# A change to a kernel

A Trainium2 kernel in raw Bass. Each change is traced through the code before it is run; then its result is given, and at the end why.

## The inputs

From the reference program:

~~~python
D_MODEL = 1024
BATCH = 1
SEQ = 256
DEPTH = 1
CHUNK = 64
Q_BLOCK = 128
HEAD_DIM = 64
D_MIX = D_MODEL
SB_HEADS = 8
SB_WIDTH = SB_HEADS * HEAD_DIM
RW_WIDTH = D_MIX - SB_WIDTH
RW_HEADS = RW_WIDTH // HEAD_DIM
DECAY_LORA = 64
AAA_LORA = 64
GATE_LORA = 128
RW_PROJ = 3 * RW_WIDTH + DECAY_LORA + AAA_LORA + GATE_LORA
PROJ_WIDTH = 3 * SB_WIDTH + RW_PROJ
D_FF = 2816
FFN_HALF = 0.5
RMS_EPS = 1e-6
LNX_EPS = 64e-5
GRID_W = 64
CTX_LEN = 256
EPS = 1e-6
N_HEADS = 8
HEAD_DIM_2 = D_MODEL // 16
QK_W = N_HEADS * 2 * HEAD_DIM_2
V_W = N_HEADS * 2 * HEAD_DIM_2
ATTN_SCALE = HEAD_DIM_2 ** -0.5
ROT_FREQS = HEAD_DIM_2 // 4
ROPE_BASE = 10000.0
LAMBDA_STD = 0.1
F_GROUPS = 4
F_GROUP_DIM = D_MODEL // 8
F_W = F_GROUPS * F_GROUP_DIM
Q_OFF = 0
K_OFF = Q_OFF + QK_W
V_OFF = K_OFF + QK_W
F_OFF = V_OFF + V_W
GA_OFF = F_OFF + F_W
GF_OFF = GA_OFF + D_MODEL
PROJ_W = GF_OFF + D_MODEL
N_GROUPS = 4
EXPERTS_PER_GROUP = 4
N_EXPERTS = N_GROUPS * EXPERTS_PER_GROUP
def setup_inputs(seed=0):
    out = dict(first_inputs(seed))
    for name, value in second_inputs(seed + 1).items():
        if name != "x":
            out[name + "_2"] = value
    return out
def setup_inputs(seed=0):
    import zlib
    import numpy as np
    out = dict(_drawn_inputs(seed))
    spreads = {}
    factors = {'sb_q_norm': 3.624,
     'sb_k_norm': 3.914,
     'rw_w2': 5.597,
     'rw_a0': 3.681,
     'rw_k_k': 4.615,
     'rw_k_a': 3.308,
     'rw_ln_w': 3.91,
     'rw_ln_b': 8.0,
     'norm_ffn2': 3.319,
     'b_mod_2': 3.524,
     'norm1_g_2': 8.0,
     'norm2_g_2': 6.545,
     'lam_q1_2': 64.0,
     'lam_k1_2': 64.0,
     'lam_q2_2': 5.192,
     'lam_k2_2': 4.702,
     'subln_g_2': 8.0,
     'b_router_group_2': 8.0,
     'b_router_expert_2': 8.0,
     'final_g_2': 8.106}
    for name, (base, spread) in spreads.items():
        noise = np.random.default_rng([zlib.crc32(name.encode()), seed]).standard_normal(out[name].shape)
        drawn = base * np.exp(spread * noise) if base else spread * noise
        out[name] = __import__('jax').numpy.asarray(drawn.astype(out[name].dtype))
    for name, factor in factors.items():
        out[name] = (out[name] * factor).astype(out[name].dtype)
    return out
~~~

## The kernel

This version passes the check below. Parts that the changes do not touch are left out, as marked.

~~~python
from contextlib import ExitStack
import numpy as np
import concourse.bass as bass
from concourse import mybir
P = 128
F32 = mybir.dt.float32
F32R = mybir.dt.float32r
U32 = mybir.dt.uint32
ACT = mybir.ActivationFunctionType
ALU = mybir.AluOpType
AX_X = mybir.AxisListType.X
T = 256
TT = T // P
D = 1024
KT = D // P
# ... lines 16 to 30 left out
CONSTS = {}
# ... lines 32 to 35 left out
for _n, _w in (("ident", 128), ("eps", 2), ("ones", 128), ("dft_d", 256), ("dft_n", 1024), ("iota", 64), ("rev", 16), ("fold", 32), ("half", 2), ("neg_half", 2),
               ("causal", 384), ("head_mean", 128), ("neg_tri", 128), ("neg_ones", 128), ("causal_add", 384),
               ("levels", 6 * 64), ("strict", 64), ("incl", 64), ("cos", 256), ("sin", 256), ("eye_st", 64)):
    N_CONST = _columns(_n, _w)
# ... lines 40 to 76 left out
    put("iota", np.tile(np.arange(64), (P, 1)))
# ... lines 78 to 116 left out
def build(nc, a, out):
    ctx = ExitStack()
    with ctx:
# ... lines 120 to 151 left out
        for group, events in shared.items():
# ... lines 153 to 156 left out
        def S(name):
            group = base.get(name, (name, 0))[0]
            if group not in sems:
                sems[group] = ctx.enter_context(nc.semaphore(group))
            return sems[group]
        def W(name, n):
            before = base.get(name, (name, 0))[1]
            return S(name), n + before if before else n
        def sb(name, shape):
            return ctx.enter_context(nc.sbuf_tensor(name, shape, F32))
# ... lines 167 to 171 left out
        cst, cst_r = with_r("cst", [P, N_CONST])
# ... lines 173 to 175 left out
        gb, gb_r = with_r("gb", [P, 2, D])
# ... lines 177 to 180 left out
        ps = ctx.enter_context(nc.psum_tensor("ps", [P, 8, 512], F32))
        def C(name):
            at, n = CONSTS[name]
            return cst[:, at:at + n]
# ... lines 185 to 187 left out
        def A(blk, n=1024, off=0):
            return arena[:, blk * 1024 + off:blk * 1024 + off + n]
        def AR(blk, n=1024, off=0):
            return arena_r[:, blk * 1024 + off:blk * 1024 + off + n]
        def tiles(blk, k=4, n=T, off=0):
            return A(blk, k * n, off).rearrange("p (k n) -> p k n", k=k)
        ident, ones, head_mean = C("ident"), C("ones"), C("head_mean")
# ... lines 195 to 210 left out
        def hi(n):
            if N_GATES <= n < N_FO:
                if (n - N_GATES) % 2:
                    past = CONSTS["causal"][0] + P
# ... lines 215 to 249 left out
        N_FO = N_WIN2 + 22
        N_AO = N_FO + 2
# ... lines 252 to 311 left out
        ctx_h = A(2, 2048).rearrange("p (k n) -> p k n", k=KT)
# ... lines 313 to 324 left out
        four_hi, four_lo = (AR(j).rearrange("p (k n) -> p k n", k=4) for j in (13, 14))
        heads_hi, heads_lo, y_mix_hi, y_mix_lo = (AR(j, 2048).rearrange("p (k n) -> p k n", k=8)
                                                  for j in (23, 25, 2, 4))
        y_mix = A(4, 2048).rearrange("p (k n) -> p k n", k=8)
        gated = A(6, 2048).rearrange("p (t n) -> p t n", t=TT)
        SLOTS = 64
        past = CONSTS["causal"][0] + P
        row_f, zero_blk = cst[0:1, past:past + 1044], cst[:, past + 1044:past + 1172]
# ... lines 333 to 348 stand in the diff
        EPS_COL, LNX_COL = C("eps")[:, 0:1], C("eps")[:, 1:2]
        def banks(b0):
            return ps[:, b0:b0 + 2, :].rearrange("p b (f n) -> p (b f) n", f=2)
        gate_row = nc.dram_tensor("gate_row", (1, 2, D), F32, kind="Internal").ap()
        block = ctx.enter_context(nc.Block())
# ... lines 354 to 361 left out
        def _(sp):
            def load(n, src, it=None, per=0):
                if n >= RING:
                    sp.wait_ge(*W("w_used", at(n - RING + 1, it, per)))
                view = slot(n).rearrange("p (k n) -> p k n", k=src.shape[1])
                sp.dma_start(view, src).then_inc(S(f"w_in_slot{n % RING}"), 16)
            def c256(name, c):
                return w_cols[name][:, :, bass.ds(c * 256, 256)]
# ... lines 370 to 403 left out
            sp.wait_ge(*W("w_used", N_FO))
# ... lines 405 to 411 left out
            def expert_pair(e0, it, first=False):
                def load_expert(m, src):
                    if first and m < RING:
                        sp.wait_ge(*W("w_used", N_EXP + m - RING + 1))
                    elif first:
                        if m == RING:
                            sp.wait_ge(*W("y_mix_lo", 4))
                            sp.wait_ge(*W("w_used", N_EXP))
                    else:
                        sp.wait_ge(*W("w_used", it * PAIR + (N_EXP + m - PAIR + 1)))
# ... lines 422 to 433 left out
            sp.dma_start(gb[:, 0, :], a["rows"][:, 0:D].broadcast_to([P, D])).then_inc(S("final_gain"), 16)
# ... lines 435 to 445 left out
        def _(pool):
# ... lines 447 to 452 left out
            pool.wait_ge(*W("w_used", N_FFN1 + 3 * FFC))
# ... lines 454 to 458 left out
            for m in (inv_t, inv_tt):
                pool.tensor_copy(m, C("eye_st").unsqueeze(1).broadcast_to([P, 16, CH])).then_inc(S("inv_init"), 1)
            pool.wait_ge(*W("sb_expo", 4))
            for level in range(6):
                for t in range(TT):
# ... lines 464 to 466 left out
                    s8 = slice(8 * t, 8 * t + 8)
                    pool.tensor_tensor(level_a[level % 2][:, s8, :], ab_t[:, s8, :],
                                       C("levels")[:, level * CH:(level + 1) * CH].unsqueeze(1).broadcast_to(
                                           [P, 8, CH]), ALU.mult).then_inc(S("level_a"), 1)
            pool.wait_ge(*W("inv_x", 12))
            pool.memset(A(20, 2048), 0.0).then_inc(S("u_zero"), 1)
            pool.wait_ge(*W("mod_kept", 3))
            pool.wait_ge(*W("gate_bias", 64))
            for j in range(4):
# ... lines 476 to 485 stand in the diff
                pe.wait_ge(*W(f"w_in_slot{n % RING}", at(16 * (n // RING + 1), it, 16 * per // RING)))
            def split_weight(n, it=None, per=0):
                pe.wait_ge(*W("w_lo", at(n_split(n) + 1, it, per)))
            def mm(out_, lhsT, rhs, start=True, stop=True, group=False):
                return pe.matmul(out_, lhsT, rhs, start=start, stop=stop, skip_group_check=group)
            def norm_transposes(tag, b0=0, src=None):
                for t in range(TT):
                    pe.wait_ge(*W(tag + "_scaled", t + 1))
                    for k in range(KT):
                        m = pe.transpose(ps[:, b0 + k // 2, (k % 2) * T + t * P:(k % 2) * T + (t + 1) * P],
                                         (xn if src is None else src)[:, t, k * P:(k + 1) * P], ident)
# ... lines 497 to 501 left out
            def mm3(out_, w, h, start=True, stop=True, group=False):
                for i, j in ((0, 0), (1, 0), (0, 1)):
                    m = pe.matmul(out_, w[i], h[j], start=start and i + j == 0, stop=stop and j == 1,
                                  skip_group_check=group)
                return m
            def ffn(n0, tag):
                def half(n, bank, it, first=False):
# ... lines 509 to 516 left out
                    m.then_inc(S("w_used"), 1)
                def down(i, it=None):
# ... lines 519 to 531 left out
                    m.then_inc(S("w_used"), 1)
# ... lines 533 to 551 left out
            def out_rows(n0, c):
# ... lines 553 to 561 left out
                m.then_inc(S("w_used"), 1)
            def mod_part(i):
# ... lines 564 to 577 left out
                m.then_inc(S("w_used"), 1)
# ... lines 579 to 597 left out
            def project(j, token_major=False):
# ... lines 599 to 616 left out
                m.then_inc(S("w_used"), 1)
            lora_w, lora_a, lora_g = small_w["w2"], small_w["a2"], small_w["g2"]
            def four(b0, f, sem):
                for k in range(4):
                    m = f(ps[:, b0 + k // 2, (k % 2) * T:(k % 2 + 1) * T], k)
                    if k % 2:
                        m.then_inc(S(sem), 1)
# ... lines 624 to 647 left out
            def by_token(src, b0, sem):
                for t in range(TT):
                    for k in range(4):
                        m = pe.transpose(ps[:, b0 + t, k * P:(k + 1) * P], src[:, k, t * P:(t + 1) * P], ident)
                    m.then_inc(S(sem), 1)
# ... lines 653 to 670 left out
            def gram(src, t, b0, sem):
                for h in range(8):
# ... lines 673 to 676 left out
                    if h % 4 == 3:
                        m.then_inc(S(sem), 1)
# ... lines 679 to 688 left out
            def sb_scores(p):
# ... lines 690 to 697 left out
                for h in range(2):
                    rows_ = slice(h * HD, (h + 1) * HD)
                    m = mm(ps[:, 2 * g + h, 256:384], kn[rows_, p, P:T], q_sb[rows_, p, P:T], start=False,
                           group=True)
# ... lines 702 to 826 left out
            def product(j, group):
# ... lines 828 to 850 left out
                m.then_inc(S("w_used"), 1)
            def keys(j, c, sem):
# ... lines 853 to 859 left out
                m.then_inc(S(sem), 1)
# ... lines 861 to 880 left out
            def gate(h, f):
# ... lines 882 to 889 left out
                if f:
                    m.then_inc(S("w_used"), 1)
# ... lines 892 to 903 left out
            def values(h):
# ... lines 905 to 911 left out
                m.then_inc(S("att_o"), 1)
# ... lines 913 to 946 left out
            for c in range(2):
# ... lines 948 to 954 left out
                m.then_inc(S("w_used"), 1)
            for c in range(4):
# ... lines 957 to 965 left out
                m.then_inc(S("w_used"), 1)
            for c in range(4):
# ... lines 968 to 970 left out
                for f, t in last_first(c == 3, range(2)):
# ... lines 972 to 976 left out
                    if c == 3 and (f, t) == (1, 0):
                        m.then_inc(S("tile_0"), 1)
                        pe.wait_ge(*W("route_shift", 1))
                        mm(ps[:, 7, 0:20], ones, shift_sum).then_inc(S("route_bias"), 1)
                m.then_inc(S("w_used"), 1)
# ... lines 982 to 991 left out
            for t in range(TT):
                pe.wait_ge(*(W("n5_cols_v", 2) if t else W("n5_cols_a", 2)))
                for c in range(2):
                    for g in range(4):
                        m = mm(ps[32 * g:32 * g + 32, 2 * t, 0:P], w_gain[:, 4 * c + g, :],
                               x4_t[:, 4 * c + g, t * P:(t + 1) * P], start=c == 0, stop=c == 1, group=True)
                m.then_inc(S("logits_t"), 1)
            for t in range(TT):
                pe.wait_ge(*(W("logits_kept_v", 1) if t else W("logits_kept_a", 1)))
                m = mm(ps[:, 1, 32 * t:32 * t + 20], logits_t[:, t * P:(t + 1) * P], C("fold")[:, 0:20])
            m.then_inc(S("logits"), 1)
            pe.wait_ge(*W("x4_done", 4))
            for t in range(TT):
                for h in range(2):
                    m = mm(ps[:, 4 + 2 * t + h, :], ident, x[:, t, h * 512:(h + 1) * 512], stop=False, group=True)
            m.then_inc(S("gathered"), 1)
            pe.wait_ge(*W("chosen", 1))
            before = C("causal")[:, 0:P]
            sel = rt(4).rearrange("p (t e) -> p t e", t=TT)
            mm(ps[:, 1, 0:32], before, rt(4), stop=False)
            mm(ps[:, 1, 16:32], ones, sel[:, 0, :], start=False).then_inc(S("places"), 1)
            mm(ps[:, 0, 32:48], ones, sel[:, 0, :], stop=False)
            mm(ps[:, 0, 32:48], ones, sel[:, 1, :], start=False).then_inc(S("places"), 1)
# ... lines 1015 to 1024 stand in the diff
                sem, before = exp_loaded(m)
                pe.wait_ge(sem, i * 16 + (before + 16))
            def gather():
                for k in range(KT):
                    for t in range(TT):
                        m = mm(ps[:, 2 + k // 4, (k % 4) * P:(k % 4 + 1) * P], xn[:, t, k * P:(k + 1) * P],
                               pick[:, t, :], start=t == 0, stop=t == 1)
# ... lines 1032 to 1038 left out
            with pe.Fori(0, n_r * (E // 2)) as i:
                for w in range(2):
                    for c in range(2):
# ... lines 1042 to 1046 left out
                        for k in range(4):
                            for e in range(2):
                                m = mm(ps[e * SLOTS:(e + 1) * SLOTS, w, :],
                                       h_sel[:, 4 * c + k, e * SLOTS:(e + 1) * SLOTS], two[e][:, k, :],
                                       start=c == 0 and k == 0, stop=c == 1 and k == 3, group=True)
# ... lines 1052 to 1067 stand in the diff
                pe.wait_ge(*W("h_sel_a", i * 4 + 8))
                for c in range(2):
                    two = [exp_slot(8 + 2 * c + e).rearrange("p (k n) -> p k n", k=2) for e in range(2)]
                    for e in range(2):
                        expert_weight(8 + 2 * c + e, i)
                    for f in range(2):
                        for h in range(2):
                            for e in range(2):
                                m = mm(ps[e * SLOTS:(e + 1) * SLOTS, 2 + h, :],
                                       hs_t[:, 2 * c + f, e * SLOTS:(e + 1) * SLOTS],
                                       two[e][:, f, h * 512:(h + 1) * 512], start=c == 0 and f == 0,
                                       stop=c == 1 and f == 1, group=True)
                                if f == 1 and h == 1:
                                    m.then_inc(S("w_used"), 1)
                pe.wait_ge(*W("pick_t", i + 2))
            scatter(n_r * (E // 2), "moe_sum")
        @block.scalar
        def _(act):
            def f(out_, in_, func, **kw):
                return act.activation(out_, in_, func, **kw)
            def fetch(func):
                f(small[:, 70:71], EPS_COL, func)
            def norm(tag):
                for t in range(TT):
# ... lines 1092 to 1097 left out
                    f(rstd[:, t:t + 1], ssum[:, t:t + 1], ACT.Sqrt, scale=1.0 / D, bias=EPS_COL).then_inc(
                        S(tag + "_root"), 1)
            def norm_cols(tag, gain, shift=None, b0=0, c=1):
                for k in range(4, 8):
                    act.wait_ge(*W(tag + "_turned", k // 2 + 1))
                    f(hall[:, c, k, :], ps[:, b0 + k // 2, (k % 2) * T:(k % 2 + 1) * T], ACT.Identity,
                      scale=gain(k), bias=shift(k) if shift else 0.0).then_inc(S(tag + "_cols_a"), 1)
            def norm_cols_hi(tag, gain):
                for k in range(KT):
                    act.wait_ge(*W(tag + "_turned", k // 2 + 1))
                    f(h_hi[:, k, :], ps[:, 4 + k // 2, (k % 2) * T:(k % 2 + 1) * T], ACT.Copy,
                      scale=gain(k)).then_inc(S(tag + "_hi"), 1)
            def split(n, it=None, per=0):
                act.wait_ge(*W(f"w_in_slot{n % RING}", at(16 * (n // RING + 1), it, 16 * per // RING)))
                if N_GATES <= n < N_FO:
                    if n < N_GATES + 2:
                        act.wait_ge(*W("roped", 8))
                    else:
                        act.wait_ge(*W("w_used", n - 1))
                elif n_split(n) >= HI_RING and not N_FFN2 <= n < N_FFN2 + HI_RING and n != N_WIN2 + 2:
                    act.wait_ge(*W("w_used", at(n - HI_RING + 1, it, per)))
                f(hi(n), slot(n), ACT.Copy).then_inc(S("w_hi"), 1)
            early = CONSTS["ident"][1] + CONSTS["eps"][1]
            act.dma_start(vec[:, :], a["vectors"]).then_inc(S("vec_in"), 16)
            act.dma_start(cst[:, 0:early], a["consts"][:, 0:early]).then_inc(S("ident_in"), 16)
# ... lines 1123 to 1126 left out
            act.dma_start(cst[:, early:], a["consts"][:, early:]).then_inc(S("consts"), 16)
# ... lines 1128 to 1133 left out
            def ffn(n0, tag):
                def chunk(i, it=None):
                    act.wait_ge(*W("w_used", at(n0 + n_gate(i) + 1, it, 6)))
# ... lines 1137 to 1151 left out
            def high_in(j):
                n = N_WIN + j
                act.wait_ge(*W(f"w_in_slot{n % RING}", 16 * (n // RING + 1)))
                f(win_hi(j), cols(n), ACT.Copy).then_inc(S("win_hi"), 1)
# ... lines 1156 to 1166 left out
            def copy_out(j):
                act.wait_ge(*W("w_used", N_WIN + j + 1))
# ... lines 1169 to 1181 left out
                f(o, bank, ACT.Copy).then_inc(S("win_copied"), 1)
# ... lines 1183 to 1198 left out
            f(w_in_, cum, ACT.Exp, scale=-DECAY).then_inc(S("decays"), 1)
            f(w_inv, cum, ACT.Exp, scale=DECAY).then_inc(S("decays"), 1)
            act.wait_ge(*W("cum", 2))
            f(w_ex, sig_w, ACT.Exp, scale=-DECAY).then_inc(S("decays"), 1)
            act.wait_ge(*W("decays", 1))
            f(w_end, w_in_.rearrange("p k (c n) -> p k c n", n=CH)[:, :, :, CH - 1], ACT.Copy).then_inc(
# ... lines 1205 to 1209 left out
            for h in range(2):
                act.wait_ge(*W("lora_g", h + 1))
                f(g_rw[:, 2 * h:2 * h + 2, :], ps[:, 4 + h, :].rearrange("p (f n) -> p f n", f=2),
                  ACT.Copy).then_inc(S("g_copied"), 1)
# ... lines 1214 to 1217 left out
            f(sq, banks(6), ACT.Sqrt, scale=float(HD)).then_inc(S("kk_norm"), 1)
# ... lines 1219 to 1237 left out
            for t in range(TT):
                act.wait_ge(*W("b_turned", t + 1))
                f(b_tok[:, t, :], ps[:, 4 + t, :], ACT.Copy).then_inc(S("b_tok"), 1)
# ... lines 1241 to 1245 left out
            for t in range(TT):
                act.wait_ge(*W("k_turned", t + 1))
                f(k_tok[:, t, :], ps[:, 6 + t, :], ACT.Copy).then_inc(S("k_tok"), 1)
# ... lines 1249 to 1253 left out
            def sb_exp(p):
# ... lines 1255 to 1263 left out
                f(sb_e[g], sb_e[g], ACT.Exp, scale=-1.0).then_inc(S("sb_exp"), 1)
# ... lines 1265 to 1272 left out
            def keep_mod(b):
                act.wait_ge(*W("w_used", N_WMOD + 8 * (b + 1)))
                f(mod_rows[:, 512 * b:512 * (b + 1)], ps[:, 6 + b % 2, :], ACT.Copy).then_inc(S("mod_kept"), 1)
# ... lines 1276 to 1291 left out
            for level in range(1, 6):
                for t in range(TT):
# ... lines 1294 to 1298 left out
                    f(inv_x[:, 8 * t:8 * t + 8, :], ps[:, t, :].rearrange("p (i n) -> p i n", n=CH),
                      ACT.Copy).then_inc(S("x_kept"), 1)
            keep_mod(1)
            for c in range(NCH):
# ... lines 1303 to 1305 left out
                f(rhs_z[rows_, c % 2, :], ps[rows_, 0, :], ACT.Copy).then_inc(S("rhs_kept"), 1)
                act.wait_ge(*W("rec_y", c + 1))
                f(y_rw[:, :, c * CH:(c + 1) * CH], ps[:, 2 + c % 2, 0:256].rearrange("p (k n) -> p k n", k=4),
                  ACT.Copy).then_inc(S("y_kept"), 1)
# ... lines 1310 to 1324 left out
            act.dma_start(gb[:, :, :], gate_row[0].partition_broadcast(P)).then_inc(S("gates_kept"), 16)
# ... lines 1326 to 1335 left out
            def ctx_columns():
                act.wait_ge(*W("mod_cols", 3))
                act.wait_ge(*W("ctx_turned", 4))
                for k in range(4, 8):
                    f(ctx_h[:, k, :], ps[:, 4 + k // 2, (k % 2) * T:(k % 2 + 1) * T], ACT.Identity,
                      scale=mod(5, k), bias=mod(4, k)).then_inc(S("ctx_cols_a"), 1)
                act.wait_ge(*W("ctx_cols_v", 4))
                act.wait_ge(*W("ctx_cols_a", 4))
                f(both_hi[:, 0], ctx_h, ACT.Copy).then_inc(S("ctx_high"), 1)
            def ctx_keys(j):
                act.wait_ge(*W("ctx_part", j + 1))
                f(k_all[:, 2 * j:2 * j + 2, 0:T], ps[:, j, :].rearrange("p (f n) -> p f n", f=2), ACT.Copy).then_inc(
# ... lines 1348 to 1357 left out
            f(both_hi[:, 1], hall[:, 1], ACT.Copy).then_inc(S("n4_high"), 1)
# ... lines 1359 to 1361 left out
            def keep_product(j):
                act.wait_ge(*W("w_used", N_WIN2 + j + 1))
# ... lines 1364 to 1367 left out
                if j < 8:
                    if j >= 2:
                        act.wait_ge(*W("roped", j - 1))
                    f(rope_raw[j % 2], halves(3 + j) if j < 3 else ps[:, 6:8, T:2 * T] if j == 3 else halves(b0),
                      ACT.Copy).then_inc(S("w2_copied"), 1)
                elif j < 12:
                    f(v_all[:, :, (j - 8) * 256:(j - 7) * 256], banks(b0), ACT.Copy).then_inc(S("w2_copied"), 1)
                else:
                    o = f_t if j < 14 else ga if j < 18 else gf
                    first = 2 * ((j - 12) % 2 if j < 14 else (j - 14) % 4)
                    f(o[:, first:first + 2, :], halves(b0), ACT.Copy).then_inc(S("w2_copied"), 1)
# ... lines 1379 to 1391 left out
            def keep_head(h):
                act.wait_ge(*W("att_o", h + 1))
                f(heads[:, h, :], ps[:, 1, 0:T], ACT.Copy).then_inc(S("heads_kept"), 1)
# ... lines 1395 to 1401 left out
            for h in range(8):
# ... lines 1403 to 1410 left out
                for t in range(TT):
                    act.wait_ge(*W("att_turned", 2 * h + t + 1))
                    if h >= 2 and t == 0:
                        act.wait_ge(*W("att_o", h - 1))
                    f(att_t[h % 2][:, :, t * P:(t + 1) * P], ps[:, 2 + t, :].rearrange("p (k n) -> p k n", k=4),
                      ACT.Copy).then_inc(S("att_t"), 1)
# ... lines 1417 to 1422 left out
            for t in range(TT):
                for g in range(2):
                    act.wait_ge(*W("dft_1", 2 * t + g + 1))
                    f(dft_mid[:, t, 2 * g:2 * g + 2, :], halves(2 * t + g), ACT.Copy).then_inc(S("dft_mid"), 1)
# ... lines 1427 to 1430 left out
            for g in range(2):
# ... lines 1432 to 1434 left out
                f(four_t[:, 2 * g:2 * g + 2, :], halves(g), ACT.Copy).then_inc(S("four_t"), 1)
                act.wait_ge(*W("four_t", g + 1))
                f(four_hi[:, 2 * g:2 * g + 2, :], four_t[:, 2 * g:2 * g + 2, :], ACT.Copy).then_inc(S("four_hi"), 1)
# ... lines 1438 to 1441 left out
            for n in range(N_AO, N_O2):
                split(n)
                if n == N_AO:
                    for j in range(2):
                        s4 = slice(4 * j, 4 * j + 4)
                        act.wait_ge(*W("heads_normed", j + 1))
                        f(heads_hi[:, s4, :], heads[:, s4, :], ACT.Copy).then_inc(S("heads_hi"), 1)
            for c in range(4):
                s2 = slice(2 * c, 2 * c + 2)
# ... lines 1451 to 1456 stand in the diff
            for t in range(TT):
                act.wait_ge(*W("x4_done", 2 * t + 2))
                f(xn[:, t, :], x[:, t, :], ACT.Square, accum_out=ssum[:, t:t + 1]).then_inc(S("n5_ss"), 1)
                act.wait_ge(*W("n5_ss", t + 1))
                f(rstd[:, t:t + 1], ssum[:, t:t + 1], ACT.Sqrt, scale=1.0 / D, bias=EPS_COL).then_inc(
                    S("n5_root"), 1)
                if t == 0:
                    for c in range(2):
                        act.wait_ge(*W("n5_turned", c + 1))
                        f(x4_t[:, 4 * c:4 * c + 4, 0:P], ps[:, 4 + c, :].rearrange("p (k n) -> p k n", k=4),
                          ACT.Copy).then_inc(S("n5_cols_a"), 1)
            act.wait_ge(*W("logits_t", 1))
            f(logits_t[:, 0:P], ps[:, 0, 0:P], ACT.Copy).then_inc(S("logits_kept_a"), 1)
            for t in range(TT):
                act.wait_ge(*W("n5_inv", t + 1))
                f(xn[:, t, :].rearrange("q (c k p) -> q c k p", c=2, k=4),
                  x[:, t, :].rearrange("q (c p k) -> q c k p", c=2, k=4), ACT.Copy,
                  scale=rstd[:, t:t + 1]).then_inc(S("n5_scaled"), 1)
# ... lines 1475 to 1481 left out
            def select():
                for k in range(4, 8):
                    f(h_sel[:, k, :], ps[:, 3, (k - 4) * P:(k - 3) * P], ACT.Identity, scale=mod(3, k),
# ... lines 1485 to 1487 left out
            with act.Fori(0, n_r * (E // 2)) as i:
                act.wait_ge(*W("w_used", i * 12 + (N_EXP + 4)))
                f(by_twos(hs, "f p"), by_twos(ps[:, 0, :], "p f"), ACT.Silu).then_inc(S("hs_silu"), 1)
                act.wait_ge(*W("w_used", i * 12 + (N_EXP + 8)))
                act.wait_ge(*W("gathered", i * 2 + 5))
# ... lines 1493 to 1498 stand in the diff
                    n = 2 * h + t + 1
                    act.wait_ge(*W("moe_sum", n))
                    f(gated[:, t, h * 512:(h + 1) * 512], ps[:, 4 + 2 * t + h, :], ACT.Square,
                      accum_out=halves_ss[:, 2 * h + t:2 * h + t + 1]).then_inc(S("n6_ss"), 1)
                    act.wait_ge(*W("n6_ss", n))
                    if h == 0:
                        f(half_mean[:, t:t + 1], halves_ss[:, t:t + 1], ACT.Identity, scale=1.0 / D,
                          bias=EPS_COL).then_inc(S("n6_mean"), 1)
                    else:
                        act.wait_ge(*W("n6_mean", t + 1))
                        f(rstd[:, t:t + 1], halves_ss[:, 2 + t:3 + t], ACT.Sqrt, scale=1.0 / D,
                          bias=half_mean[:, t:t + 1]).then_inc(S("n6_root"), 1)
        @block.vector
        def _(v):
# ... lines 1513 to 1517 left out
            stt, ts, tt = v.scalar_tensor_tensor, v.tensor_scalar, v.tensor_tensor
            def norm_rows(tag):
                for t in range(TT):
# ... lines 1521 to 1526 left out
                    ts(o, src, rstd[:, t:t + 1], None, ALU.mult).then_inc(S(tag + "_scaled"), 1)
            def split(n, it=None, per=0):
                v.wait_ge(*W("w_hi", at(n_split(n) + 1, it, per)))
                tt(lo(n), slot(n), hi(n), ALU.subtract).then_inc(S("w_lo"), 1)
            def norm_cols_lo(tag, gain):
                for k in range(KT):
                    v.wait_ge(*W(tag + "_hi", (k // 2 + 1) * 2))
                    stt(h_lo[:, k, :], ps[:, 4 + k // 2, (k % 2) * T:(k % 2 + 1) * T], gain(k), h_hi[:, k, :],
                        ALU.mult, ALU.subtract).then_inc(S(tag + "_lo"), 1)
# ... lines 1536 to 1545 left out
            def add_rows(tag, used, scale):
                tile_0_of = {"x1_done": 1, "x2_done": 2, "x3_done": 3}
                for t in range(TT):
                    v.wait_ge(*(W("w_used", used) if t else W("tile_0", tile_0_of[tag])))
                    for h in range(2):
                        s = slice(h * 512, (h + 1) * 512)
                        stt(x[:, t, s], ps[:, 4 + 2 * t + h, :], scale, x[:, t, s], ALU.mult, ALU.add).then_inc(
                            S(tag), 1)
            def ffn(n0, tag):
                def chunk(i, it=None):
# ... lines 1556 to 1558 left out
                    v.wait_ge(*W("w_used", at(n0 + n_up(i) + 1, it, 6)))
                    v.wait_ge(*W(tag + "_silu", at(i + 1, it, 2)))
                    if i >= 2:
                        v.wait_ge(*W("w_used", at(n0 + n_down(i - 2) + 1, it, 6)))
# ... lines 1563 to 1569 left out
                    tt(h_low, h, h_high, ALU.subtract).then_inc(S(tag + "_hidden"), 1)
# ... lines 1571 to 1584 left out
            ts(mu_rest, vec[:, VEC_AT["rw_mu"][0]:VEC_AT["rw_mu"][0] + 14], -1.0, 1.0, ALU.mult, ALU.add).then_inc(
# ... lines 1586 to 1590 left out
            def mod_columns():
                for q, r, j, gain in ((0, 0, 0, None), (0, 1, 4, None), (1, 0, 1, "norm1_g_2"),
# ... lines 1593 to 1607 left out
                    if gain:
                        g0 = VEC_AT[gain][0]
                        link(m)
                        stt(c_, c_, 1.0, vec[:, g0:g0 + 8], ALU.add, ALU.mult).then_inc(S("mod_cols"), 1)
            def low_in(j):
                n = N_WIN + j
                v.wait_ge(*W("win_hi", j + 1))
                tt(lo_cols(n), slot(n).rearrange("p (k n) -> p k n", k=KT), win_hi(j), ALU.subtract).then_inc(S("win_lo_v"), 1)
# ... lines 1616 to 1621 left out
            ts(small[:, 20:21], V("sb_q_norm"), 0.125, None, ALU.mult).then_inc(S("q_gain"), 1)
# ... lines 1623 to 1639 left out
            tt(sig_w, cum, sig_w, ALU.subtract).then_inc(S("cum"), 1)
# ... lines 1641 to 1643 left out
            for k in range(4):
                ts(kk[:, k, :], xk[:, k, :], V("rw_k_k", k), None, ALU.mult).then_inc(S("kk_raw"), 1)
# ... lines 1646 to 1661 left out
            stt(kk, kk, 1.0, sq, ALU.mult, ALU.mult).then_inc(S("kk_unit"), 1)
# ... lines 1663 to 1671 left out
            v.wait_ge(*W("w_used", N_WIN + 3))
            for j, src, scale, w in ((0, kk, "neg_half", w_ex), (1, xr, "half", w_in_)):
                for q in range(2):
                    stt(arz[:, q, :, :, j, :].rearrange("p k c n -> p (k c) n"), chunks(src),
                        C(scale)[:, q:q + 1], chunks(w), ALU.mult, ALU.mult).then_inc(S("arz"), 1)
# ... lines 1677 to 1681 left out
            stt(bonus, banks(4), float(HD), xv, ALU.mult, ALU.mult).then_inc(S("bonus_v"), 1)
# ... lines 1683 to 1686 left out
            stt(q_sb, q_raw, small[:, 20:21], sb_sq_q, ALU.mult, ALU.mult).then_inc(S("q_ready"), 1)
            v.wait_ge(*W("arz", 4))
            for t in range(TT):
                v.wait_ge(*W("v_turned", t + 1))
                for q in range(2):
                    ts(vz[:, q, t, :], ps[:, 6 + t, :], C("half")[:, q:q + 1], None, ALU.mult).then_inc(
# ... lines 1693 to 1695 left out
            stt(kn, kn, V("sb_k_norm"), sb_sq_k, ALU.mult, ALU.mult).then_inc(S("kn"), 1)
            v.wait_ge(*W("w_end", 1))
            for sem, ab, rb, b0 in (("gram_b", ab_t, rb_t, 0), ("gram_k", ak_t, rk_t, 4)):
                for j in range(4):
                    v.wait_ge(*W(sem, j + 1))
                    src = ps[:, b0 + j, :].rearrange("p (i w n) -> p i w n", w=2, n=CH)
                    for w, o, mask in ((0, ab, "strict"), (1, rb, "incl")):
                        tt(o[:, 4 * j:4 * j + 4, :], src[:, :, w, :],
                           C(mask).unsqueeze(1).broadcast_to([P, 4, CH]), ALU.mult).then_inc(S(sem + "_masked"), 1)
# ... lines 1705 to 1810 left out
            tt(both_lo[:, 1], hall[:, 1], both_hi[:, 1], ALU.subtract).then_inc(S("n4_lo"), 1)
            l0 = VEC_AT["lam_q1_2"][0]
            tt(small[:, 34:36], vec[:, l0:l0 + 2], vec[:, l0 + 2:l0 + 4], ALU.mult).then_inc(S("lam_prod"), 1)
            ts(small[:, 44:45], V("subln_g_2"), 1.0 - LAM_INIT, None, ALU.mult).then_inc(S("head_gain"), 1)
            swap = list(range(16, 32)) + list(range(16))
            wide = lambda name: C(name).unsqueeze(1).broadcast_to([P, 2, T])
            for j in range(8):
# ... lines 1818 to 1825 left out
                if j < 4:
# ... lines 1827 to 1829 left out
                    v.sem_inc(S("roped"), 1)
                else:
# ... lines 1832 to 1834 left out
                    v.sem_inc(S("roped"), 1)
            for j in range(10, 15):
                split(N_WIN2 + j)
            def row_max(n):
# ... lines 1839 to 1842 left out
                ts(small[:, 28 + 2 * t:30 + 2 * t], mx, -HD ** -0.5, None, ALU.mult).then_inc(S("att_max"), 1)
            def combine(n):
# ... lines 1845 to 1854 left out
                stt(o, probs[n % 4][:, 1, :], s_[:, 1:2], o, ALU.mult, ALU.add).then_inc(S("att_a"), 1)
# ... lines 1856 to 1872 left out
            def four_rest(g):
                v.wait_ge(*W("four_hi", g + 1))
                tt(four_lo[:, 2 * g:2 * g + 2, :], four_t[:, 2 * g:2 * g + 2, :], four_hi[:, 2 * g:2 * g + 2, :],
                   ALU.subtract).then_inc(S("four_lo"), 1)
# ... lines 1877 to 1884 left out
            for j in range(2):
# ... lines 1886 to 1889 left out
                stt(ho, ho, small[:, 44:45], heads_rms[:, s4, :], ALU.mult, ALU.mult).then_inc(S("heads_normed"), 1)
# ... lines 1891 to 1893 left out
                tt(heads_lo[:, s4, :], ho, heads_hi[:, s4, :], ALU.subtract).then_inc(S("heads_lo"), 1)
            v.wait_ge(*W("gates_sig", 2))
            for c in range(2):
                v.wait_ge(*W("w_used", N_FO + c + 1))
# ... lines 1898 to 1901 left out
            for c in range(4):
# ... lines 1903 to 1905 left out
                v.wait_ge(*W("w_used", N_AO + c + 1))
# ... lines 1907 to 1910 left out
                tt(y_mix_lo[:, s2, :], y_mix[:, s2, :], y_mix_hi[:, s2, :], ALU.subtract).then_inc(
# ... lines 1912 to 1918 left out
            tt(shift_sum[0:1, :], shift_sum[0:1, :], row_f[:, 1024:1044], ALU.add).then_inc(S("route_shift"), 1)
            for t in range(TT):
                v.wait_ge(*(W("w_used", N_O2 + 4) if t else W("tile_0", 4)))
# ... lines 1922 to 1965 left out
            tt(r4(6), of_group, b4(r1(2)), ALU.subtract).then_inc(S("route_max"), 1)
# ... lines 1967 to 1994 left out
            e = step(tt(e44(16), rev44, b44(11), ALU.is_equal))
# ... lines 1996 to 2001 left out
            p = step(ts(rt(21), rt(4), 1.0, 1e6, ALU.subtract, ALU.mult))
# ... lines 2003 to 2006 left out
            tt(tab(pos_tab, 0), turned(rt(20)), turned(rt(21)), ALU.add).then_inc(S("tables"), 1)
            v.wait_ge(*W("tables", 1))
            def build_pick(i):
                for t in range(TT):
                    for e in range(2):
# ... lines 2012 to 2024 stand in the diff
                       ALU.add).then_inc(S("h_sel_v"), 1)
            build_pick(0)
            v.wait_ge(*W("places", 2))
            link(v.tensor_reduce(rt(22, 1), ps[:, 0, 32:48], AX_X, ALU.max))
            for r in range(1, 4):
                m = ts(rt(23, 4)[:, r:r + 1], rt(22, 1), float(SLOTS * r), None, ALU.is_gt)
            link(m)
            link(v.tensor_reduce(rt(22, 1), rt(23, 4)[:, 1:4], AX_X, ALU.add))
            link(ts(rt(22, 1), rt(22, 1), 1.0, None, ALU.add))
# ... lines 2034 to 2036 left out
            for r in range(1, 4):
                ts(tab(pos_tab, r), tab(pos_tab, 0), -float(SLOTS * r), None, ALU.add).then_inc(S("tables"), 1)
            ts(pos_tab[:, 128:136], C("iota")[:, 0:8], 0.0, None, ALU.mult).then_inc(S("tables"), 1)
# ... lines 2040 to 2044 left out
            link(ts(r1(18), r1(9), 1.0, None, ALU.add))
            link(tt(r1(17), r1(17), r1(18), ALU.mult))
            link(v.reciprocal(r1(17), r1(17)))
            link(tt(r1(18), r1(17), r1(9), ALU.mult))
            link(tt(r16(13), r16(13), b16(r1(17)), ALU.mult))
            link(tt(r16(16), r16(16), b16(r1(18)), ALU.mult))
            link(tt(rt(19), rt(13), rt(16), ALU.add))
            for r in range(4):
# ... lines 2053 to 2059 stand in the diff
                v.wait_ge(*W("w_used", i * 12 + (N_EXP + 8)))
                v.wait_ge(*W("hs_silu", i + 1))
                tt(by_twos(hs, "f p"), by_twos(hs, "f p"), by_twos(ps[:, 1, :], "p f"), ALU.mult).then_inc(S("hs"), 1)
                v.wait_ge(*W("gathered", i * 2 + 4))
                select()
# ... lines 2065 to 2076 stand in the diff
                link(v.reciprocal(rstd[:, t:t + 1], rstd[:, t:t + 1]))
                stt(xn[:, t, :].rearrange("p (b n) -> p b n", b=2), ps[:, 4 + 2 * t:6 + 2 * t, :], rstd[:, t:t + 1],
                    gb[:, 0, :].rearrange("p (b n) -> p b n", b=2), ALU.mult, ALU.mult).then_inc(S("final"), 1)
def kernel(**inputs):
# ... lines 2081 to 2093 left out
~~~

## The check

Each version is built for the chip and then run in the instruction-level simulator with its race detector on. The run must end, and the outputs must be finite and agree with the reference within bounds. A version can fail by a data race, a semaphore race, a deadlock, NaN or inf, wrong values, a read of memory that it has not written, or a refusal by the build. The simulator fills memory that was never written with NaN and refuses most reads of bytes that still belong to an earlier tile. The race detector takes semaphore waits and drains, with what follows from them, as order. Queue order serves between TensorE's matmuls and transposes, except in the row-tile case below; on another engine it does not order a compute instruction's write after an earlier compute instruction's read, whatever the distance. It also counts as data races, when nothing orders them, two engines on one PSUM bank and 32-partition quadrant, reads included; two matmuls from different row tiles of one tiling mode into one bank and quadrant; and two Pool instructions in which different Q7 cores both read or both write the same 16 partitions, the cores being counted from each operand's start partition. A wait on an engine's compute instruction covers its earlier compute instructions. Most reads of SBUF or PSUM bytes last written under another tensor's name are refused, padding included.

## Change 1, to the kernel above

~~~diff
--- before.py
+++ after.py
@@ -333,16 +333,19 @@
         w_route = cst[:, past + 1172:past + 1332].rearrange("p (k n) -> p k n", k=KT)
         logits_t = cst[:, past + 1332:past + 1588]
         w_gain = c_pad
-        w_shift, shift_sum = A(9, 160).rearrange("p (k n) -> p k n", k=KT), A(9, 20, 160)
-        logit_bias, logit = A(9, 20, 192), A(9, 64, 224).rearrange("p (t n) -> p t n", t=TT)
+        w_shift = A(25, 160).rearrange("p (k n) -> p k n", k=KT)
+        shift_sum, logit_bias = (cst[:, past + j:past + j + 20] for j in (1844, 1864))
+        logit = cst[:, past + 1884:past + 1948].rearrange("p (t n) -> p t n", t=TT)
         x4_t = hall[:, 1]
         h_sel = A(0).rearrange("p (k n) -> p k n", k=KT)
         hs, hs_t = A(1, 512), A(1, 512, 512).rearrange("p (k n) -> p k n", k=4)
         def by_twos(m, order):
             return m.rearrange(f"q (c {order}) -> q c f p", c=2, f=2)
-        y_e = A(10)
-        pick, pick_g = (A(3, 256, j).rearrange("p (t n) -> p t n", t=TT) for j in (0, 256))
-        pick_t = cst[:, past + 1588:past + 1844].rearrange("p (t n) -> p t n", t=TT)
+        y_e = A(2).rearrange("p (h n) -> p h n", h=2)
+        y_hi, y_lo = (AR(j).rearrange("p (h n) -> p h n", h=2) for j in (9, 10))
+        pick, pick_s = (A(3, 256, j).rearrange("p (t n) -> p t n", t=TT) for j in (0, 256))
+        gates_now, gate_s = A(4, 4, 280), A(4, 1, 288)
+        pick_t = cst_r[:, past + 1588:past + 1844].rearrange("p (t n) -> p t n", t=TT)
         pos_tab, gate_tab = A(4, 136), A(4, 136, 136)
         n_rounds = A(4, 1, 272)
         rt = lambda j, n=32: A(8, n, 32 * j)
@@ -476,10 +479,6 @@
                 gates = mod_rows.rearrange("p (v n) -> p v n", n=256)[32 * j:32 * j + 1, 2:6:3, :]
                 pool.tensor_tensor(gates, gates, gate_bias[32 * j:32 * j + 1, :, :], ALU.add).then_inc(
                     S("gates_biased"), 1)
-            pool.wait_ge(*W("att_o", 8))
-            pool.wait_ge(*W("w_used", N_AO + 2))
-            pool.memset(y_e, 0.0).then_inc(S("y_kept_v"), 2)
-            pool.memset(pick_t, 0.0).then_inc(S("pick_t"), 1)
         @block.tensor
         def _(pe):
             def weight(n, it=None, per=0):
@@ -1015,10 +1014,12 @@
             def scatter(i, sem=None):
                 pe.wait_ge(*W("pick_t", i + 1))
                 for h in range(2):
-                    pe.wait_ge(*W("y_kept_v", i * 2 + (h + 1)))
                     for t in range(TT):
-                        m = mm(ps[:, 4 + 2 * t + h, :], pick_t[:, t, :], y_e[:, h * 512:(h + 1) * 512], start=False,
-                               stop=False, group=True)
+                        for y in (y_hi, y_lo):
+                            if t == 0:
+                                pe.wait_ge(*W("y_hi" if y is y_hi else "y_lo", i * 2 + (h + 1)))
+                            m = mm(ps[:, 4 + 2 * t + h, :], pick_t[:, t, :], y[:, h, :], start=False, stop=False,
+                                   group=True)
                         if sem:
                             m.then_inc(S(sem), 1)
             def expert_weight(m, i):
@@ -1052,16 +1053,19 @@
                                 if k == 3:
                                     m.then_inc(S("w_used"), 1)
                 pe.wait_ge(*W("picked", i + 2))
-                pe.wait_ge(*W("y_kept_v", i * 2 + 2))
+                pe.wait_ge(*W("y_full", i * 2 + 2))
                 gather()
                 pe.wait_ge(*W("hs", i + 1))
                 for k in range(4):
                     m = pe.transpose(ps[:, 0, k * P:(k + 1) * P], hs[:, k * P:(k + 1) * P], ident)
                 m.then_inc(S("hs_turned"), 1)
                 scatter(i)
-                pe.wait_ge(*W("picked_g", i + 1))
+                pe.wait_ge(*W("picked_s", i + 1))
                 for t in range(TT):
-                    m = pe.transpose(ps[:, 1, t * P:(t + 1) * P], pick_g[:, t, :], ident)
+                    pe.transpose(ps[:, 1, t * P:(t + 1) * P], pick_s[:, t, :], ident)
+                for t in range(TT):
+                    m = mm(ps[:, 1, T:T + 2], pick_s[:, t, :], gates_now.rearrange("p (e t) -> p t e", t=TT)[:, t, :],
+                           start=t == 0, stop=t == 1)
                 m.then_inc(S("pick_turned"), 1)
                 pe.wait_ge(*W("hs_t", i + 1))
                 pe.wait_ge(*W("h_sel_v", i * 4 + 8))
@@ -1451,6 +1455,13 @@
                 split(N_O2 + c)
                 act.wait_ge(*W("y_mix", c + 1))
                 f(y_mix_hi[:, s2, :], y_mix[:, s2, :], ACT.Copy).then_inc(S("y_mix_hi"), 1)
+            act.wait_ge(*W("w_used", N_AO))
+            for o in (y_hi, y_lo):
+                f(o, cst[:, 0:1024].rearrange("p (h n) -> p h n", h=2), ACT.Copy, scale=0.0).then_inc(S("y_zero"), 1)
+            f(pick_t, cst[:, 0:256].rearrange("p (t n) -> p t n", t=TT), ACT.Copy, scale=0.0).then_inc(S("y_zero"), 1)
+            act.wait_ge(*W("y_zero", 3))
+            for sem, n in (("y_full", 2), ("y_hi", 2), ("y_lo", 2), ("pick_t", 1)):
+                act.sem_inc(S(sem), n)
             fetch(ACT.Sqrt)
             act.wait_ge(*W("route_bias", 1))
             f(logit_bias, ps[:, 7, 0:20], ACT.Copy).then_inc(S("route_c0"), 1)
@@ -1493,6 +1504,9 @@
                 select()
                 act.wait_ge(*W("hs_turned", i + 1))
                 f(hs_t, ps[:, 0, :].rearrange("p (k n) -> p k n", k=4), ACT.Copy).then_inc(S("hs_t"), 1)
+                for h in range(2):
+                    act.wait_ge(*W("y_full", i * 2 + (h + 3)))
+                    f(y_hi[:, h, :], y_e[:, h, :], ACT.Copy).then_inc(S("y_hi"), 1)
             fetch(ACT.Sqrt)
             for h in range(2):
                 for t in range(TT):
@@ -2012,13 +2026,12 @@
                         p_ = pos_tab[:, bass.ds(i * 4 + (2 * e + t), 1)]
                         m = ts(pick[:, t, e * SLOTS:(e + 1) * SLOTS], C("iota"), p_, None, ALU.is_equal)
                 m.then_inc(S("picked"), 1)
-            def build_pick_g(i):
+            def build_pick_s(i):
                 for t in range(TT):
                     for e in range(2):
                         p_ = pos_tab[:, bass.ds(i * 4 + (2 * e + t), 1)]
-                        g_ = gate_tab[:, bass.ds(i * 4 + (2 * e + t), 1)]
-                        m = ts(pick_g[:, t, e * SLOTS:(e + 1) * SLOTS], C("iota"), p_, g_, ALU.is_equal, ALU.mult)
-                m.then_inc(S("picked_g"), 1)
+                        ts(pick_s[:, t, e * SLOTS:(e + 1) * SLOTS], C("iota"), p_, None, ALU.is_equal)
+                v.tensor_copy(gates_now, gate_tab[:, bass.ds(i * 4, 4)]).then_inc(S("picked_s"), 1)
             def select():
                 for k in range(4):
                     ts(h_sel[:, k, :], ps[:, 2, k * P:(k + 1) * P], mod(3, k), mod(2, k), ALU.mult,
@@ -2053,7 +2066,7 @@
                 v.tensor_copy(tab(gate_tab, r), turned(rt(19))).then_inc(S("tables"), 1)
             ts(gate_tab[:, 128:136], C("iota")[:, 0:8], 0.0, None, ALU.mult).then_inc(S("tables"), 1)
             v.wait_ge(*W("tables", 10))
-            build_pick_g(0)
+            build_pick_s(0)
             v.wait_ge(*W("rounds", 1))
             n_r = v.value_load(n_rounds[0:1, 0:1].bitcast(U32), min_val=1, max_val=4)
             with v.Fori(0, n_r * (E // 2)) as i:
@@ -2065,12 +2078,20 @@
                 v.wait_ge(*W("gathered", i * 2 + 5))
                 build_pick(i + 2)
                 v.wait_ge(*W("pick_turned", i + 1))
+                for e in range(2):
+                    s = slice(e * SLOTS, (e + 1) * SLOTS)
+                    v.tensor_copy(gate_s[s, :], ps[s, 1, T + e:T + e + 1]).then_inc(S("gate_s"), 1)
                 v.tensor_copy(pick_t, ps[:, 1, 0:T].rearrange("p (t n) -> p t n", t=TT)).then_inc(S("pick_t"), 1)
-                build_pick_g(i + 1)
+                build_pick_s(i + 1)
+                v.wait_ge(*W("gate_s", i * 2 + 2))
                 v.wait_ge(*W("w_used", i * 12 + (N_EXP + 12)))
                 for h in range(2):
-                    s = slice(h * 512, (h + 1) * 512)
-                    tt(y_e[:, s], ps[:, 2 + h, :], gb[:, 1, s], ALU.mult).then_inc(S("y_kept_v"), 1)
+                    v.wait_ge(*W("y_lo", i * 2 + (h + 1)))
+                    stt(y_e[:, h, :], ps[:, 2 + h, :], gate_s, gb[:, 1, h * 512:(h + 1) * 512], ALU.mult,
+                        ALU.mult).then_inc(S("y_full"), 1)
+                for h in range(2):
+                    v.wait_ge(*W("y_hi", i * 2 + (h + 3)))
+                    tt(y_lo[:, h, :], y_e[:, h, :], y_hi[:, h, :], ALU.subtract).then_inc(S("y_lo"), 1)
             v.wait_ge(*W("final_gain", 16))
             for t in range(TT):
                 v.wait_ge(*W("n6_root", t + 1))
~~~

### Trace

1. The hunks in order.
 - Views: `w_shift` goes to A(25), and `shift_sum`, `logit_bias`, `logit` to cst past+1844..1948. `y_e` goes to A(2), and `y_hi`/`y_lo` are F32R at blocks 9 and 10. `pick_g` becomes `pick_s`; `gates_now` is A(4) 280..283 and `gate_s` A(4) 288. `pick_t` becomes F32R.
 - Pool: the memsets of `y_e` and `pick_t` go, with their waits and increments.
 - PE `scatter`: two products per (h, t) into banks 4-7, waiting on `y_hi` and `y_lo`.
 - PE loop: `y_full` before `gather`, `picked_s`, and a gate product into bank 1 columns 256..257.
 - ACT: zeroing with `y_zero`, then four `sem_inc`s; in the loop, `y_hi` copies.
 - Vector: `build_pick_s`, `gate_s` copies, `stt` into `y_e`, then `y_lo`.

2. Do the new cst columns fit and lie free? After `past` come causal 256, head_mean 128, neg_tri 128, neg_ones 128, causal_add 384, levels 384, strict 64, incl 64, cos 256, sin 256, eye_st 64. That is 2112 columns, so past+1948 is inside. 1844..1948 lies in sin (1792..2048), above `pick_t`, which ends at 1844. The listed views `row_f`, `zero_blk`, `w_route`, `logits_t` end by 1588. Sin serves roping, and the gate weights' `hi` also reaches from `past`; its size is left out. Those are consumed by the products before `w_used` N_FO. Vector writes `shift_sum` after its wait `W("w_used", N_AO + c + 1)` with c=3, and PE got there through the roped keys. The old readers are therefore ordered. Closed as far as printed.

3. Is A(25) free for `w_shift`? `heads_lo` spans blocks 25-26. Its reader is the attention output projection, c 0..3, finished by `w_used` N_AO+4, which Vector has waited on at the printed loop. The `w_shift` writer is left out (lines 1912-1918, or a DMA near 405-411). A DMA right after `w_used` N_FO would be overtaken by `heads_lo`; the name, together with the separately loaded `w_route`, points to a Vector product instead. An expert load into those blocks waits for `y_mix_lo` 4 and `w_used` N_EXP. The last O2 increment comes after PE's `W("route_shift", 1)`, so the sum has been made by then. Not fully decided by printed lines, but no failure shows.

4. Is the zeroing ordered after earlier users of blocks 9 and 10? The literal wait is N_AO, weaker than Pool's N_AO+2 and `att_o` 8. On ACT it stands after `act.wait_ge(*W("y_mix", c + 1))` for c=3, and Vector makes `y_mix` after `w_used` N_AO+4. The effective order is stronger than Pool's. In block 9, only columns 0..288 were known to be in use before; the rest has no printed user. The sources cst[:,0:1024] are ident, eps, ones, dft_d and half of dft_n, all loaded constants, so times 0.0 gives zero. `y_zero` 3 is waited on before the `sem_inc`s, so the zeros have landed before anyone is told.

5. First trip, i=0, `scatter(0)`: `pick_t` 1, `y_hi` 1 and 2, `y_lo` 1 and 2 are all supplied by ACT. Product 0 times 0 leaves the residual in banks 4-7. `pe.wait y_full` 2 is ACT's too. `y_e` is never zeroed, but who reads it first? ACT, at `y_full` 3, after Vector's first `stt`. Closed.

6. Can different engines' increments meet one wait? `y_full`: ACT +2, then Vector, whose first `stt` waits `y_lo` 1, which ACT raises after `y_full`. `pick_t`: ACT +1; Vector's first is after `pick_turned` 1, which PE gives after `scatter(0)` waited `pick_t` 1. `y_lo`: ACT's increment is waited on by Vector before its own. `y_hi` is ACT alone. No race.

7. Gate product. `pick_s[:, t, :]` is [128 tokens, 128 slots]; `gates_now` viewed "(e t) -> t e" gives [128, 2] with step 2. Table index i*4+2e+t agrees with (e t). Output row slot, column e; Vector takes rows 0..63 from column T and 64..127 from T+1. The right gate reaches each slot. t=0 has start and t=1 accumulates, with nothing between in bank 1; the Trainium skill's PSUM page says `first_mm` clears bits over the bank, not data, so the transposes at 0..255 stay. Both operands are F32 and N=2. Closed.

8. Bank 1 accesses. PE writes after `hs` i+1, when Vector has read the up product. Vector reads `gate_s` and `pick_t` after `pick_turned` i+1. The next trip's bank 1 products follow `W("pick_t", i + 2)`, whose increment is later on Vector than the `gate_s` copies. No collision.

9. `gate_s` hazards. Read after write: `W("gate_s", i * 2 + 2)` covers both copies. The write in trip i+1 follows `stt` reads of trip i; is that ordered? Vector waits `y_hi` i*2+4 at the end of trip i, and ACT gives it after `y_full` i*2+4, which both `stt`s precede. Ordered.

10. `gates_now` and `pick_s` are rewritten by `build_pick_s(i + 1)` after `pick_turned` i+1, after PE's last read. The `tensor_copy` increment covers the preceding `ts` writes. At most n_r*8 = 32 trips: the last index is 128..131, inside the 136-wide table whose 128..135 are zeroed. Table writes are waited on by `tables` 10.

11. `y_e` reuse. Trip 1, h=0 waits `y_lo` 3, h=1 waits 4: ACT's 2 plus trip 0's two. These cover Vector's own `y_lo` reads of `y_e`. ACT's reads of `y_e` were waited on through `y_hi`. A middle trip i=5: waits `y_lo` 11, 12, supply 2+10. Sound.

12. `y_hi` and `y_lo` rewrites against `scatter(i)`: ACT waits `y_full` i*2+3, made after `w_used` i*12+N_EXP+12, whose matmul is later on PE than `scatter(i)`. Vector's `y_lo` has the same order. `pick_t` is rewritten after `pick_turned`, also later than `scatter(i)`.

13. Banks 2 and 3: `gather` in trip i+1 waits `y_full` i*2+4, after both `stt` reads. The final `scatter(n)` waits `pick_t` n+1, `y_hi` and `y_lo` up to 2n+2; both totals are 2+2n. `moe_sum` is raised once per (h, t), after the `y_lo` product, so ACT's n = 2h+t+1 still fits.

14. Deadlock? ACT's `y_hi` needs `y_full`, which needs `w_used` +12, which needs `hs_t` and `h_sel_a`, both earlier on ACT. Vector's `y_hi` wait needs only that. No cycle.

15. Legality and values. `stt` has one PSUM tensor, an SBUF [P,1] scalar and an SBUF tensor. Scatter operands are both F32R, written through the F32R views; 0/1 picks are exact, and hi plus remainder keeps `y_e`. Gating rows before scatter equals gating the pick. No doubled or missing term.

16. Space in A(2): `y_mix_hi` is finished by N_EXP. `exp_slot` is left out, so an overlap there cannot be excluded, nor can the net four extra semaphores against the 256 on the core, of which some are reserved, or an entry for an old name in `shared`.

17. No printed line leads to a failure. The riskiest new access is `gate_s` rewritten after the previous `stt` reads, closed by `W("y_hi", i * 2 + (h + 3))`. The doubt that remains is in unseen placements. The forecast is a pass.

Verdict before the run: it passes the check (chance of passing: 75 in 100).

### Result

The version passed the check. It also gave the right result on a Trainium2 chip.

## Why change 1 passed

A near version failed with a data race:

~~~text
PsumBankConflict: PSUM bank conflict (core 0): PE WRITE(ps) and the earlier DVE READ(ps) both use PSUM bank 1, partitions 0-31, and nothing orders them: the earlier instruction is DVE instruction #638 and engine PE is only synchronized with DVE instructions through #637.
Prior Instruction I-9150 : DVE TensorCopy out=[dt.float32@arena_set+4384:[[27648, 64], [1, 1]]] in=[dt.float32@ps_set+768:[[4096, 64], [1, 1]]]  update:S[gate_s]++1
[cut]
~~~

From that version to this one:

~~~diff
--- before.py
+++ after.py
@@ -2079,8 +2079,8 @@
                 build_pick(i + 2)
                 v.wait_ge(*W("pick_turned", i + 1))
-                v.tensor_copy(pick_t, ps[:, 1, 0:T].rearrange("p (t n) -> p t n", t=TT)).then_inc(S("pick_t"), 1)
                 for e in range(2):
                     s = slice(e * SLOTS, (e + 1) * SLOTS)
                     v.tensor_copy(gate_s[s, :], ps[s, 1, T + e:T + e + 1]).then_inc(S("gate_s"), 1)
+                v.tensor_copy(pick_t, ps[:, 1, 0:T].rearrange("p (t n) -> p t n", t=TT)).then_inc(S("pick_t"), 1)
                 build_pick_s(i + 1)
                 v.wait_ge(*W("gate_s", i * 2 + 2))
~~~

The tightest place is PSUM bank 1. Each trip PE writes transposes to columns 0..255 and the gate products to 256..257 of `ps[:, 1, ...]`, and Vector reads both: twice for `gate_s`, once for `pick_t`. In the next trip PE writes bank 1 again with the up product. Before that, PE's printed link back to these reads is the previous trip's closing wait, `pe.wait_ge(*W("pick_t", i + 2))`; the wait in `scatter` comes only after the up product.

In this version the `pick_t` copy is the last of the three reads, so its increment covers the two `gate_s` copies before it: by the check's statement, a wait on an engine's compute instruction covers its earlier compute instructions.

The near version issued the `pick_t` copy first. Its message says PE is synchronized with DVE only through #637, while the unordered reader is #638, a `TensorCopy` from `ps` into the arena that updates `gate_s`, 64 partitions by one column. The likely #637 is the `pick_t` copy just ahead of it. The same wait then left the gate reads uncovered. The bank rule is in the Trainium skill's page on PSUM: two engines on one bank and quadrant at once collide, reads included, whatever the columns.

The trace in hindsight. The forecast was right. Step 8 decided it: it put the `pick_t` increment "later on Vector than the `gate_s` copies", which is exactly what the near version reversed. Steps 2, 3 and 16 rested partly on left-out lines: earlier users of the sin columns, the writer of `w_shift`, `exp_slot`, and the semaphore groups in `shared`. The pass settles these for the check: no race, overlap or refusal arose there. Step 17 named the `gate_s` rewrite as riskiest; it is closed by `W("y_hi", i * 2 + (h + 3))`, but the near run shows bank 1 was the narrower place.

To carry over. When a change adds reads of a PSUM bank on an engine that signals the writer through one increment, check that the increment sits on the last of those reads or on a later compute instruction of that engine, or comes behind that engine's own wait or drain that covers those reads, since a wait covers only what was issued up to it.
